# A change to a kernel

A Trainium2 kernel in raw Bass. Each change is traced through the code before it is run; then its result is given, and at the end why.

## The inputs

From the reference program:

~~~python
D_MODEL = 1024
BATCH = 1
SEQ = 512
DEPTH = 1
DEC_BATCH = 1
DEC_SEQ = 256
PAST_LEN = 128
MIX_W = D_MODEL
ATT_W = MIX_W // 2
ATT_HEADS = 4
ATT_V_DIM = ATT_W // ATT_HEADS
ATT_QK_DIM = ATT_V_DIM // 2
ROT_DIM = ATT_QK_DIM // 4
ROPE_THETA = 500000.0
Q_BLOCK = 128
M_W = MIX_W - ATT_W
M_HEADS = 4
M_HEAD_DIM = M_W // M_HEADS
M_CHUNK = 128
CONV_K = 5
N_GATES = 4 * M_HEADS
SPLITS = (ATT_W, ATT_W, ATT_W, M_W, M_W, M_W, M_W, N_GATES)
PROJ_W = sum(SPLITS)
SPLIT_AT = tuple(sum(SPLITS[:j + 1]) for j in range(len(SPLITS) - 1))
PEER_HEADS = 8
PEER_QDIM = 256
PEER_HALF = PEER_QDIM // 2
N_KEYS = 128
N_EXPERTS = N_KEYS * N_KEYS
PEER_TOPK = 16
PEER_BLOCK = 128
PLE_DIM = 256
EPS = 1e-6
kernel_name = "hymba_diffattn_mlstm_peer_encoder"
_drawn_inputs = setup_inputs
def setup_inputs(seed: int = 0) -> dict:
    key = jax.random.key(seed)
    ks = jax.random.split(key, 24)
    f32 = jnp.float32
    nrm = lambda k, shape, scale: jax.random.normal(k, shape, f32) * scale
    gain = lambda k, shape: 1.0 + 0.02 * jax.random.normal(k, shape, f32)
    f_bias = jnp.linspace(3.0, 6.0, M_HEADS, dtype=f32)
    zb = jnp.zeros((M_HEADS,), f32)
    gate_off = jnp.stack([zb, f_bias, zb, f_bias])
    gate_bias = (0.1 * jax.random.normal(ks[6], (DEPTH, 4, M_HEADS), f32) + gate_off).reshape(DEPTH, N_GATES)
    return {
        "x_prompt": nrm(ks[0], (BATCH, SEQ, D_MODEL), 1.0),
        "x_sample": nrm(ks[1], (DEC_BATCH, DEC_SEQ, D_MODEL), 1.0),
        "p_prompt": nrm(ks[2], (DEPTH, BATCH, SEQ, PLE_DIM), 1.0),
        "p_sample": nrm(ks[3], (DEPTH, DEC_BATCH, DEC_SEQ, PLE_DIM), 1.0),
        "norm_mix": gain(ks[4], (DEPTH, D_MODEL)),
        "w_in": nrm(ks[5], (DEPTH, D_MODEL, PROJ_W), D_MODEL ** -0.5),
        "gate_bias": gate_bias,
        "conv_qk": nrm(ks[7], (DEPTH, CONV_K, 2 * M_W), CONV_K ** -0.5),
        "lambda_qk": nrm(ks[8], (DEPTH, 4, ATT_QK_DIM), 0.1),
        "attn_gain": gain(ks[9], (DEPTH, ATT_V_DIM)),
        "mlstm_gain": gain(ks[10], (DEPTH, M_W)),
        "w_out": nrm(ks[11], (DEPTH, MIX_W, D_MODEL), MIX_W ** -0.5),
        "norm_ffn": gain(ks[12], (DEPTH, D_MODEL)),
        "peer_wq": nrm(ks[13], (DEPTH, D_MODEL, PEER_HEADS * PEER_QDIM), D_MODEL ** -0.5),
        "peer_subkeys": nrm(ks[14], (DEPTH, PEER_HEADS, 2, N_KEYS, PEER_HALF), PEER_HALF ** -0.5),
        "peer_u": nrm(ks[15], (DEPTH, N_EXPERTS, D_MODEL), D_MODEL ** -0.5),
        "peer_v": nrm(ks[16], (DEPTH, N_EXPERTS, D_MODEL), PEER_HEADS ** -0.5),
        "norm_ple": gain(ks[17], (DEPTH, D_MODEL)),
        "ple_w_gate": nrm(ks[18], (DEPTH, D_MODEL, D_MODEL), D_MODEL ** -0.5),
        "ple_w_proj": nrm(ks[19], (DEPTH, PLE_DIM, D_MODEL), PLE_DIM ** -0.5),
        "norm_final": gain(ks[20], (D_MODEL,)),
    }
def setup_inputs(seed=0):
    import zlib
    import numpy as np
    out = dict(_drawn_inputs(seed))
    spreads = {}
    factors = {'attn_gain': 9.719,
     'mlstm_gain': 8.529,
     'norm_ffn': 9.068,
     'norm_ple': 64.0,
     'norm_final': 8.674}
    for name, (base, spread) in spreads.items():
        noise = np.random.default_rng([zlib.crc32(name.encode()), seed]).standard_normal(out[name].shape)
        drawn = base * np.exp(spread * noise) if base else spread * noise
        out[name] = __import__('jax').numpy.asarray(drawn.astype(out[name].dtype))
    for name, factor in factors.items():
        out[name] = (out[name] * factor).astype(out[name].dtype)
    return out
~~~

## The kernel

This version passes the check below. Parts that the changes do not touch are left out, as marked.

~~~python
from contextlib import ExitStack
import concourse.bass as bass
from concourse import mybir
ALU = mybir.AluOpType
ACT = mybir.ActivationFunctionType
AX = mybir.AxisListType
F32 = mybir.dt.float32
U32 = mybir.dt.uint32
BF16 = mybir.dt.bfloat16
P = 128
D = 1024
DC = D // P
NT = 6
TOK = NT * P
SEQS = [(0, 4), (4, 2)]
H = 4
HALF = 8
QK = 64
NGATE = 16
PH = 8
K16 = 16
NSLOT = PH * K16
EPS = 1e-6
LAM_INIT = 0.2
# ... lines 25 to 41 stand in the diff
        def sb(name, shape, dt=F32):
# ... lines 43 to 49 stand in the diff
            for d in dims:
                n *= d
            assert at + n <= WORDS, (at, dims)
            v = arena[:, at:at + n]
            if len(dims) == 2:
                return v.rearrange("p (a b) -> p a b", a=dims[0])
            if len(dims) == 3:
                return v.rearrange("p (a b c) -> p a b c", a=dims[0], b=dims[1])
            return v
        X = view(0, NT, D)
        HT_AT = NT * D
        hT = view(HT_AT, DC, TOK)
        catT = hT
        W_AT = HT_AT + DC * TOK
        W = view(W_AT, 2, DC, 512)
        FREE = W_AT + 2 * DC * 512
# ... lines 66 to 68 left out
        at = FREE + 2 * H * (516 + 260)
# ... lines 70 to 98 left out
        uf = view(R1, 4, DC * NK)
        ubf = arena[:, R1 + 4 * D:R1 + 6 * D].bitcast(BF16)
        uh = [ubf[:, (2 * i) * D:(2 * i + 1) * D].rearrange("p (c n) -> p c n", c=DC) for i in range(2)]
        ul = [ubf[:, (2 * i + 1) * D:(2 * i + 2) * D].rearrange("p (c n) -> p c n", c=DC) for i in range(2)]
# ... lines 103 to 111 stand in the diff
        onehot = view(S_AT + 4096, NSLOT, K16)
        hn2 = view(S_AT, 2, D)
# ... lines 114 to 134 stand in the diff
        plp = view(O_AT + 1024, 2, 512)
        small = sb("small", [P, 1024])
        spos = [0]
        def tiny(*dims, dt=F32):
# ... lines 139 to 161 left out
        rstd = tiny(NT)
# ... lines 163 to 173 left out
        ars = tiny(NT * H)
        nmax = tiny(2, 2)
# ... lines 176 to 182 stand in the diff
            for d in dims:
# ... lines 184 to 190 stand in the diff
                v = v.rearrange("p (a b) -> p a b", a=dims[0])
# ... lines 192 to 203 stand in the diff
        bestv = peer_tiny(PH, K16)
        bestc = peer_tiny(PH, K16, dt=U32)
        rank_u = peer_tiny(NSLOT, dt=U32)
        rank = peer_tiny(NSLOT)
# ... lines 208 to 217 stand in the diff
        x_ready = [sem(f"x_ready{t}") for t in range(NT)]
        w_ready = [sem(f"w_ready{i}") for i in range(2)]
# ... lines 220 to 223 left out
        mk = sem("mk")
        N = {k: {e: sem(f"{k}_{e}") for e in ("ssq", "var", "rstd", "hn", "trans", "hT")}
# ... lines 226 to 248 left out
        x_split = sem("x_split")
        u_ready = [sem(f"u_ready{i}") for i in range(4)]
        uh_done, u_split = sem("uh_done"), sem("u_split")
        up_done = sem("up_done")
        gelu_done = sem("gelu_done")
        ga_out = [sem("ga_out0"), sem("ga_out1")]
        chosen, tab_trans, tab_done, gate_ready = sem("chosen"), sem("tab_trans"), sem("tab_done"), sem("gate_ready")
# ... lines 256 to 263 stand in the diff
        vl_done = sem("vl_done")
        act_done = sem("act_done")
        dn_done = sem("dn_done")
        add_done = sem("add_done")
# ... lines 268 to 273 left out
        def x_rows(t):
            src = x_a if t < 4 else x_b
            r = (t - seq_of(t)[0]) * P
            return src[r:r + P, :]
# ... lines 278 to 285 stand in the diff
            if not isinstance(value, int):
                eng.sem_inc(held[{nc.vector.engine: "dve", nc.gpsimd.engine: "pool", nc.scalar.engine: "act"}[eng.engine]], 1)
        w_blocks = [w_in[:, c:c + 512] for _, c in BLOCKS]
        w_blocks += [w_out[:, 512 * i:512 * i + 512] for i in range(2)]
# ... lines 290 to 301 left out
        def _(sp):
# ... lines 303 to 306 left out
            sp.dma_start(X[:, 0], x_rows(0)).then_inc(x_ready[0], 16)
            sp.dma_start(wbc, row_of(norm_mix)).then_inc(wbc_ready, 16)
            for t in range(1, NT):
                sp.dma_start(X[:, t], x_rows(t)).then_inc(x_ready[t], 16)
# ... lines 311 to 316 left out
            sp.dma_start(mgain, mlstm_gain).then_inc(consts_ready, 16)
# ... lines 318 to 323 left out
            for t in range(NT):
                sp.dma_start(X[:, t], x_rows(t)).then_inc(x_ready[t], 16)
            sp.wait_ge(att_done, NT * H)
            sp.wait_ge(cat_done, 2 * NT)
            sp.dma_start(wbc2, row_of(norm_ffn)).then_inc(wbc_ready, 16)
            sp.dma_start(subk, subkeysT).then_inc(subk_ready, 16)
# ... lines 330 to 332 left out
            sp.wait_ge(x_split, 2)
            with sp.Fori(0, NK // 4) as i:
# ... lines 335 to 352 stand in the diff
            sp.dma_start(pT[:, :, 512:TOK], pT_b.rearrange("(c p) n -> p c n", p=P)).then_inc(ple_ready, 16)
            sp.dma_start(wp, ple_w_proj.rearrange("(c p) n -> p c n", p=P)).then_inc(ple_ready, 16)
# ... lines 355 to 357 left out
            sp.dma_start(wbc2, row_of(norm_final)).then_inc(wbc_ready, 16)
# ... lines 359 to 366 left out
        def _(pool):
            g = nc.gpsimd
            g.memset(ident[:], 0.0).then_inc(mk, 1)
            g.iota(iota16, pattern=[[1, K16]], base=0, channel_multiplier=0,
                   allow_small_or_imprecise_dtypes=True).then_inc(mk, 1)
# ... lines 372 to 378 stand in the diff
            g.memset(preA[:, :, 514:516], 0.0).then_inc(made, 1)
            g.memset(preB[:, :, 0:2], 0.0).then_inc(made, 1)
# ... lines 381 to 388 stand in the diff
                                base=-row, pattern=[[0, P]], channel_multiplier=1).then_inc(made, 1)
            for h in range(H):
# ... lines 391 to 398 left out
                                        pattern=[[sign, P]], channel_multiplier=-sign).then_inc(w_mask, 1)
            for q in range(2 * PH):
# ... lines 401 to 422 stand in the diff
                for t in range(NT):
                    pe.wait_ge(N[k]["hn"], t + 1)
                    for half in range(2):
                        n = 2 * t + half
                        if n >= 2:
                            pe.wait_ge(N[k]["hT"], n - 1)
                        src = (hn if k == "mix" else hn2)[:, t % 2]
                        for c in range(4):
                            mm = nc.tensor.transpose(ps[:, half, c * P:(c + 1) * P],
                                                     src[:, (4 * half + c) * P:(4 * half + c + 1) * P], ident[:])
                        mm.then_inc(N[k]["trans"], 1)
            def contract(out, lhs, rhs, n=DC):
                for c in range(n):
                    mm = nc.tensor.matmul(out, lhs(c), rhs(c), start=(c == 0), stop=(c == n - 1))
# ... lines 437 to 439 left out
            pe.wait_ge(N["mix"]["hT"], 2 * NT)
            pe.wait_ge(consts_ready, 16 * 6)
            for kind in range(2):
                contract(ps[0:36, 2 + kind, :], lambda c: gw[:, c, kind, :], lambda c: hT[:, c, 0:512])
                contract(ps[0:36, 4 + kind, 0:256], lambda c: gw[:, c, kind, :],
                         lambda c: hT[:, c, 512:TOK]).then_inc(gates_done, 1)
# ... lines 446 to 452 left out
            def qk_transposes(u):
# ... lines 454 to 456 left out
                for c in range(4):
                    mm = nc.tensor.transpose(ps[:, 6 + u % 2, c * P:(c + 1) * P], stg[:, u % 2, c * P:(c + 1) * P], ident[:])
                mm.then_inc(qk_trans, 1)
            for n, (name, _) in enumerate(BLOCKS):
                pe.wait_ge(w_ready[n % 2], 16 * (n // 2 + 1))
                Wn = W[:, n % 2]
                if name in ("mq", "mk"):
                    for f in range(4):
                        for t0, nt in SEQS:
                            bank_free(grp)
                            mm = contract(ps[:, 2 + grp % 4, 0:nt * P], lambda c: Wn[:, c, f * P:(f + 1) * P],
# ... lines 468 to 470 left out
                else:
                    for t in range(NT):
                        bank_free(grp)
                        mm = contract(ps[:, 2 + grp % 4, :], lambda c: hT[:, c, t * P:(t + 1) * P], lambda c: Wn[:, c, :])
# ... lines 475 to 569 left out
            for i in range(2):
                n = NIN + i
                pe.wait_ge(w_ready[n % 2], 16 * (n // 2 + 1))
                for t in range(NT):
# ... lines 574 to 576 left out
                    mm = contract(ps[:, 2 + g % 4, :], lambda c: catT[:, c, t * P:(t + 1) * P], lambda c: W[:, n % 2, c, :])
# ... lines 578 to 581 left out
            for q in range(2 * PH):
# ... lines 583 to 587 left out
                for t0, nt in SEQS:
                    b = 2 + 2 * (q % 2) + (t0 > 0)
                    mm = contract(ps[:, b, 0:nt * P], lambda c: W[:, n % 2, c, (q % 4) * P:(q % 4 + 1) * P],
                                  lambda c: hT[:, c, t0 * P:(t0 + nt) * P])
                mm.then_inc(pq_done, 1)
                def score(q):
# ... lines 594 to 596 left out
                    for t in range(NT):
                        mm = nc.tensor.matmul(ps[:, 6 + t // 4, (t % 4) * P:(t % 4 + 1) * P], qT[:, q % 2, t * P:(t + 1) * P],
                                              subk[:, q, :], start=True, stop=True)
                    mm.then_inc(ps_done, 1)
# ... lines 601 to 603 left out
            pe.sem_inc(up_done, 2)
            pe.sem_inc(g_mm, 2)
            def up(n, k):
                pe.wait_ge(u_split, n + 5)
                pe.wait_ge(gelu_done, n + 1)
                for c in range(DC):
                    for w, x in ((uh, xh), (uh, xl), (ul, xh)):
                        for b in range(2):
                            mm = nc.tensor.matmul(ps[:, 2 * (k % 2) + b, 0:HALF_T], w[k % 2][:, c, :],
                                                  x[:, c, b * HALF_T:(b + 1) * HALF_T],
                                                  start=(c == 0 and w is uh and x is xh),
                                                  stop=(c == DC - 1 and w is ul))
                mm.then_inc(up_done, 1)
            def gate_matrices(n, k):
# ... lines 618 to 630 stand in the diff
            pe.wait_ge(x_split, 2)
# ... lines 632 to 661 stand in the diff
            pe.wait_ge(x_done, 1)
            norm_transposes("ple")
            pe.wait_ge(N["ple"]["hT"], 2 * NT)
# ... lines 665 to 676 left out
        def _(act):
            a = nc.scalar
            def norm(k):
                for t in range(NT):
# ... lines 681 to 685 left out
                    a.activation(j, X[:, t], ACT.Square, accum_out=ssq[:, t:t + 1]).then_inc(N[k]["ssq"], 1)
                act.wait_ge(N[k]["var"], 1)
                a.activation(rstd, var, ACT.Sqrt).then_inc(N[k]["rstd"], 1)
            def norm_copies(k):
                for n in range(2 * NT):
                    t, half = divmod(n, 2)
# ... lines 692 to 696 left out
            def qk_copy(u):
                act.wait_ge(qk_trans, u + 1)
                t, part = u % NT, u // NT
# ... lines 700 to 797 left out
            for t in range(NT):
# ... lines 799 to 802 left out
                for h in range(H):
                    ins = a.activation(catT[:, H + h, t * P:(t + 1) * P], ps[:, 1, h * P:(h + 1) * P], ACT.Copy,
                                       scale=mgain[:, h:h + 1])
                ins.then_inc(cat_done, 1)
# ... lines 807 to 809 left out
            for q in range(2 * PH):
# ... lines 811 to 813 left out
                a.activation(qT[:, q % 2, 0:512], ps[:, 2 + 2 * (q % 2), :], ACT.Copy)
                a.activation(qT[:, q % 2, 512:TOK], ps[:, 3 + 2 * (q % 2), 0:256], ACT.Copy).then_inc(pq_copied, 1)
            act.sem_inc(gelu_done, 2)
# ... lines 817 to 822 stand in the diff
                a.activation(gst_a[:, k % 2].rearrange("p (b n) -> p b n", b=2),
                             ps[:, 2 * (k % 2):2 * (k % 2) + 2, 0:HALF_T], ACT.Gelu).then_inc(gelu_done, 1)
                wait_for(act, gelu_done, n + 3)
                act.dma_start(scr_a[bass.ds(n, 1)].rearrange("o p n -> (o p) n"), gst_a[:, k % 2]).then_inc(ga_out[k % 2], 16)
            def gate_exps(t):
                wait_for(act, best_ready, t + 1)
                a.activation(gate, bestv.rearrange("p a b -> p (a b)"), ACT.Exp).then_inc(gate_e, 1)
            def load_scores(t):
                wait_for(act, chosen, t)
                act.dma_start(now, scr_s[bass.ds(t, 1)].rearrange("o p q n -> (o p) (q n)")).then_inc(now_ready, 16)
            for q in range(2):
# ... lines 834 to 867 stand in the diff
            for g in range(2 * NT):
# ... lines 869 to 875 left out
        def _(dve):
            v = nc.vector
            steps = [0]
            def link(ins):
                steps[0] += 1
                ins.then_inc(dve_step, 1)
                dve.wait_ge(dve_step, steps[0])
            def norm(k, gain, loads):
# ... lines 884 to 886 left out
                dve.wait_ge(N[k]["rstd"], 1)
                dve.wait_ge(wbc_ready, 16 * loads)
                for t in range(NT):
# ... lines 890 to 894 left out
                    v.scalar_tensor_tensor((hn if k == "mix" else hn2)[:, t % 2], X[:, t], rstd[:, t:t + 1], gain,
                                           ALU.mult, ALU.mult).then_inc(y_ready if k == "fin" else N[k]["hn"], 1)
# ... lines 897 to 960 left out
            KSCALE = float(P) ** -0.5
# ... lines 962 to 1024 left out
            for t in range(NT):
                for arr, r in ((att, ars), (mo, mrs)):
                    x = arr[:, t].rearrange("p (h n) -> p h n", h=H)
                    v.tensor_tensor(x, x, r[:, t * H:(t + 1) * H].unsqueeze(2).to_broadcast([P, H, P]),
                                    ALU.mult).then_inc(cnorm, 1)
            for g in range(2 * NT):
# ... lines 1031 to 1034 left out
                v.tensor_tensor(x, ps[:, 2 + g % 4, :], x, ALU.add).then_inc(out_added, 1)
            dve.wait_ge(out_added, 2 * NT)
            norm("ffn", wbc2, 2)
            for q in range(2 * PH):
                dve.wait_ge(ps_done, q + 1)
                if q >= 2:
                    dve.wait_ge(score_out[q % 2], 16 * (q // 2))
                v.tensor_copy(sst[:, q % 2, 0:4], ps[:, 6, :].rearrange("p (t n) -> p t n", t=4))
# ... lines 1043 to 1052 stand in the diff
                    k[0] += 1
                    ins.then_inc(topk_step, 1)
                    wait_for(dve, topk_step, t * TOPK_STEPS + k[0])
                def top16(vals, inds, src):
# ... lines 1057 to 1076 left out
                for shift, half, e in ((True, 0, e1), (False, 1, e2)):
# ... lines 1078 to 1084 left out
                    tlink(v.tensor_tensor(onehot, rank.unsqueeze(2).to_broadcast([P, NSLOT, K16]),
                                          iota16.unsqueeze(1).to_broadcast([P, NSLOT, K16]), ALU.is_equal))
                    yield
                    oh4 = onehot.rearrange("p (h j) r -> p h j r", h=PH)
                    tlink(v.tensor_tensor(oh4, oh4, topf[:, :, half].unsqueeze(2).to_broadcast([P, PH, K16, K16]), ALU.mult))
# ... lines 1090 to 1095 stand in the diff
                wait_for(dve, gate_e, t + 1)
                g3 = gate.rearrange("p (h n) -> p h n", h=PH)
                tlink(v.tensor_reduce(gsum, g3, AX.X, ALU.add))
                tlink(v.reciprocal(gsum, gsum))
# ... lines 1100 to 1192 stand in the diff
                dve.wait_ge(pg_sig, g + 1)
                if g >= 2:
                    dve.wait_ge(pp_used, g - 1)
                link(v.tensor_tensor(plp[:, g % 2], ps[:, 3 + 2 * (g % 2), :], sig[:, g % 2], ALU.mult))
                x = X[:, t, 512 * i:512 * i + 512]
                v.tensor_tensor(x, x, plp[:, g % 2], ALU.add).then_inc(pp_used, 1)
            dve.wait_ge(pp_used, 2 * NT)
            norm("fin", wbc2, 4)
def kernel(**inputs):
# ... lines 1202 to 1204 left out
    def arr(name):
        return np.ascontiguousarray(inputs[name])
# ... lines 1207 to 1211 left out
        for kind in range(2):
# ... lines 1213 to 1215 left out
    half = np.arange(0, 2 * HALF, 2, dtype=np.float32) / np.float32(2 * HALF)
# ... lines 1217 to 1219 left out
    arrays = {
# ... lines 1221 to 1224 left out
        "conv_w": arr("conv_qk")[0].T.reshape(2 * H, P, 5).transpose(1, 0, 2),
        "lambda_qk": arr("lambda_qk")[0], "attn_gain": arr("attn_gain")[0][:, None],
# ... lines 1227 to 1233 stand in the diff
    arrays = {k: np.ascontiguousarray(a) for k, a in arrays.items()}
    nc = bacc.Bacc("TRN2", target_bir_lowering=False, num_devices=1)
    args = [nc.dram_tensor(k, a.shape, mybir.dt.from_np(a.dtype), kind="ExternalInput").ap() for k, a in arrays.items()]
# ... lines 1237 to 1240 left out
~~~

## The check

Each version is built for the chip and then run in the instruction-level simulator with its race detector on. The run must end, and the outputs must be finite and agree with the reference within bounds. A version can fail by a data race, a semaphore race, a deadlock, NaN or inf, wrong values, a read of memory that it has not written, or a refusal by the build. The simulator fills memory that was never written with NaN and refuses most reads of bytes that still belong to an earlier tile.

## Change 1, to the kernel above

~~~diff
--- before.py
+++ after.py
@@ -25,17 +25,22 @@
 NEG = -3.0e38
 NK = 128
 TU = 8
-HALF_T = TOK // 2
+ND = NT - 1
+DTOK = ND * P
+HALF_T = DTOK // 2
+UNITS = P // TU
+RING = 2
+TAIL_ROWS = 6
+NBANK = 5
 GRP = 4
 NGRP = NK // GRP
-U_FIRST = 2
+U_FIRST = 4
 TOPK_STEPS = 48 + 2 + 25 + 10 + 1 + 2
-TABLE_STEPS = 5
 BLOCKS = [("mq", 1536), ("mk", 2048), ("mv", 2560), ("mo", 3072), ("aq", 0), ("ak", 512), ("av", 1024)]
 GATE0 = 3584
 NIN = len(BLOCKS)
 def hymba_layer(nc, x_a, x_b, pT_a, pT_b, norm_mix, w_in, gate_w, gate_b, conv_w, lambda_qk, attn_gain,
-                mlstm_gain, w_out, norm_ffn, peer_wq, subkeysT, uT, peer_v, norm_ple,
+                mlstm_gain, w_out, norm_ffn, peer_wq, subkeysT, uT, peer_u, peer_v, norm_ple,
                 ple_w_gate, ple_w_proj, norm_final, rope, y_a, y_b):
     ctx = ExitStack()
     with ctx:
@@ -43,7 +48,7 @@
             return ctx.enter_context(nc.sbuf_tensor(name, shape, dt))
         def sem(name):
             return ctx.enter_context(nc.semaphore(name))
-        WORDS = 48300
+        WORDS = 48640
         arena = sb("arena", [P, WORDS])
         def view(at, *dims):
             n = 1
@@ -103,9 +108,9 @@
         G_AT = R1 + 6 * D
         gst = view(G_AT, NK, P)
         X_AT = G_AT + NK * P
-        xbf = arena[:, X_AT:X_AT + DC * TOK].bitcast(BF16)
-        xh = xbf[:, 0:DC * TOK].rearrange("p (c n) -> p c n", c=DC)
-        xl = xbf[:, DC * TOK:2 * DC * TOK].rearrange("p (c n) -> p c n", c=DC)
+        xbf = arena[:, X_AT:X_AT + DC * DTOK].bitcast(BF16)
+        xh = xbf[:, 0:DC * DTOK].rearrange("p (c n) -> p c n", c=DC)
+        xl = xbf[:, DC * DTOK:2 * DC * DTOK].rearrange("p (c n) -> p c n", c=DC)
         S_AT = X_AT + DC * TOK
         now = view(S_AT, 2 * PH * P)
         cand = view(S_AT + 2048, PH, K16 * K16)
@@ -114,21 +119,25 @@
         junk2 = view(S_AT + 2 * D, D)
         wbc2 = view(S_AT + 3 * D, D)
         O_AT = S_AT + 6144
-        obf = arena[:, O_AT:O_AT + 4096].bitcast(BF16)
-        oh = [obf[:, i * 4096:(i + 1) * 4096].rearrange("p (t a n) -> p t a n", t=TU, a=4) for i in range(2)]
-        gst_a = view(O_AT + 4096, 2, TOK)
+        oh = view(O_AT, 2 * TU, 2, NK)
+        gst_a = view(O_AT + 4096, 2, DTOK)
+        E_AT = O_AT + 4096 + 2 * DTOK
+        xn = view(E_AT, D)
+        rows = [view(E_AT + D, D), view(X_AT + DC * DTOK, D)]
+        assert E_AT + 2 * D <= WORDS
         subk = view(O_AT, 2 * PH, P)
         qT = view(O_AT + 2048, 2, TOK)
         sst = view(O_AT + 3584, 2, NT, P)
-        assert O_AT + 4096 + 2 * TOK <= WORDS
+        assert X_AT + DC * DTOK + D <= S_AT
         vf = view(G_AT, 2, GRP, D)
         vbf = arena[:, G_AT + 2 * GRP * D:G_AT + 4 * GRP * D].bitcast(BF16).rearrange(
             "p (s a k n) -> p s a k n", s=2, a=2, k=GRP)
-        af = view(X_AT, 2, GRP, TOK)
-        gf = view(X_AT + 2 * GRP * TOK, 2, GRP, TOK)
-        abf = arena[:, O_AT:O_AT + 2 * GRP * TOK].bitcast(BF16).rearrange(
+        af = [view(at, GRP, DTOK) for at in (S_AT, X_AT)]
+        gf = [view(at + GRP * DTOK, GRP, DTOK) for at in (S_AT, X_AT)]
+        assert X_AT + 2 * GRP * DTOK <= X_AT + DC * DTOK
+        abf = arena[:, O_AT:O_AT + 2 * GRP * DTOK].bitcast(BF16).rearrange(
             "p (s a k n) -> p s a k n", s=2, a=2, k=GRP)
-        assert O_AT + 2 * GRP * TOK <= WORDS
+        assert O_AT + 2 * GRP * DTOK <= E_AT
         pT = view(X_AT, 2, TOK)
         wp = view(X_AT + 2 * TOK, 2, D)
         sig = view(O_AT, 2, 512)
@@ -176,7 +185,7 @@
         z = tiny(2, 2)
         rz = tiny(2)
         nl = tiny(1)
-        pk = sb("pk", [P, 2800])
+        pk = sb("pk", [P, 2740])
         kp = [0]
         def peer_tiny(*dims, dt=F32):
             n = 1
@@ -184,7 +193,7 @@
                 n *= d
             v = pk[:, kp[0]:kp[0] + n]
             kp[0] += n
-            assert kp[0] <= 2800
+            assert kp[0] <= 2740
             if dt != F32:
                 v = v.bitcast(dt)
             if len(dims) == 2:
@@ -192,12 +201,6 @@
             elif len(dims) == 3:
                 v = v.rearrange("p (a b c) -> p a b c", a=dims[0], b=dims[1])
             return v
-        def pk_bf16(*dims):
-            n = 1
-            for d in dims:
-                n *= d
-            v = peer_tiny(n // 2).bitcast(BF16)
-            return v.rearrange("p (a b) -> p a b", a=dims[0]) if len(dims) == 2 else v
         topv = peer_tiny(PH, 2, K16)
         topi = peer_tiny(PH, 2, K16, dt=U32)
         topf = peer_tiny(PH, 2, K16)
@@ -208,10 +211,14 @@
         e1 = peer_tiny(NSLOT)
         e2 = peer_tiny(NSLOT)
         gate = peer_tiny(NSLOT)
-        eT = pk_bf16(5, P)
-        rest = peer_tiny(2, P)
+        eT = peer_tiny(3, P)
         iota_f = peer_tiny(NK)
-        iota_b = pk_bf16(NK)
+        idx = peer_tiny(NSLOT, dt=U32)
+        idx_now = peer_tiny(RING, dt=U32)
+        gate0 = peer_tiny(NSLOT)
+        dots = peer_tiny(NSLOT)
+        coef = peer_tiny(NSLOT)
+        dots_now = peer_tiny(UNITS)
         gsum = peer_tiny(PH)
         iota16 = peer_tiny(K16)
         ps = ctx.enter_context(nc.psum_tensor("ps", [P, 8, 512], F32))
@@ -256,8 +263,13 @@
         oh_ready = sem("oh_ready")
         g_mm, g_evac = sem("g_mm"), sem("g_evac")
         g_out = sem("g_out")
-        x_done, weighed, table_step = sem("x_done"), sem("weighed"), sem("table_step")
+        x_done, weighed = sem("x_done"), sem("weighed")
         held = {e: sem(f"held_{e}") for e in ("dve", "pool", "act")}
+        idx_ready, idx_staged = sem("idx_ready"), sem("idx_staged")
+        row_ready = [sem("row_ready0"), sem("row_ready1")]
+        row_used = sem("row_used")
+        dots_copied, dots_done, coef_gelu, coef_done, xn_done = (sem(n) for n in (
+            "dots_copied", "dots_done", "coef_gelu", "coef_done", "xn_done"))
         v_ready = [sem("v_ready0"), sem("v_ready1")]
         ga_ready = [sem("ga_ready0"), sem("ga_ready1")]
         vh_done = sem("vh_done")
@@ -278,8 +290,8 @@
         def row_of(w):
             return w.rearrange("(a n) -> a n", a=1).to_broadcast([P, D])
         scr_s = nc.dram_tensor("scr_scores", (NT, P, 2 * PH, P), F32, kind="Internal").ap()
-        scr_a = nc.dram_tensor("scr_gelu", (NK, P, TOK), F32, kind="Internal").ap()
-        scr_g = nc.dram_tensor("scr_gates", (NK, P, TOK), F32, kind="Internal").ap()
+        scr_a = nc.dram_tensor("scr_gelu", (NK, P, DTOK), F32, kind="Internal").ap()
+        scr_g = nc.dram_tensor("scr_gates", (NK, P, DTOK), F32, kind="Internal").ap()
         v_rows = peer_v.rearrange("(a b) d -> a b d", b=NK)
         def wait_for(eng, signal, value):
             eng.wait_ge(signal, value)
@@ -335,18 +347,27 @@
                 for k in range(4):
                     sp.wait_ge(u_split, i * 4 + k + 1)
                     sp.dma_start(uf[:, k], uT[bass.ds(i * 4 + k, 1)].rearrange("o p n -> (o p) n")).then_inc(u_ready[k], 16)
-            sp.wait_ge(g_out, 16 * NT + 16)
+            def load_v(g, b):
+                sp.wait_ge(vl_done, g * GRP + GRP)
+                sp.dma_start(vf[:, b], v_rows[:, bass.ds(g * GRP, GRP), :]).then_inc(v_ready[b], 16)
+            def load_weights(g, b):
+                sp.wait_ge(act_done, g * GRP + GRP)
+                sp.dma_start(af[b], scr_a[bass.ds(g * GRP, GRP)].rearrange("k p n -> p k n")).then_inc(ga_ready[b], 16)
+                sp.dma_start(gf[b], scr_g[bass.ds(g * GRP, GRP)].rearrange("k p n -> p k n")).then_inc(ga_ready[b], 16)
+            sp.wait_ge(g_out, 16 * ND + 16)
+            load_v(0, 0)
+            load_v(1, 1)
+            for b in range(2):
+                sp.wait_ge(ga_out[b], 16 * GRP // 2 + 16)
+            load_weights(0, 0)
+            sp.wait_ge(up_done, NK + 2)
             for b in range(2):
                 sp.wait_ge(ga_out[b], 16 * NK // 2 + 16)
-            sp.wait_ge(up_done, NK + 2)
-            with sp.Fori(0, NGRP // 2) as i:
+            load_weights(1, 1)
+            with sp.Fori(1, NGRP // 2) as i:
                 for b in range(2):
-                    k2 = i * (2 * GRP) + b * GRP
-                    sp.wait_ge(vl_done, k2 + GRP)
-                    sp.dma_start(vf[:, b], v_rows[:, bass.ds(k2, GRP), :]).then_inc(v_ready[b], 16)
-                    sp.wait_ge(act_done, k2 + GRP)
-                    sp.dma_start(af[:, b], scr_a[bass.ds(k2, GRP)].rearrange("k p n -> p k n")).then_inc(ga_ready[b], 16)
-                    sp.dma_start(gf[:, b], scr_g[bass.ds(k2, GRP)].rearrange("k p n -> p k n")).then_inc(ga_ready[b], 16)
+                    load_v(i * 2 + b, b)
+                    load_weights(i * 2 + b, b)
             sp.wait_ge(x_done, 1)
             sp.dma_start(wbc2, row_of(norm_ple)).then_inc(wbc_ready, 16)
             sp.dma_start(pT[:, :, 0:512], pT_a.rearrange("(c p) n -> p c n", p=P)).then_inc(ple_ready, 16)
@@ -372,7 +393,6 @@
             g.iota(iota_f, pattern=[[1, NK]], base=0, channel_multiplier=0,
                    allow_small_or_imprecise_dtypes=True).then_inc(mk, 1)
             pool.wait_ge(mk, 3)
-            g.tensor_copy(iota_b, iota_f).then_inc(mk, 1)
             g.affine_select(out=ident[:], in_=ident[:], compare_op=ALU.not_equal, fill=1.0, base=0,
                             pattern=[[-1, P]], channel_multiplier=1).then_inc(made, 1)
             g.memset(preA[:, :, 0:2], 0.0).then_inc(made, 1)
@@ -381,8 +401,9 @@
             g.memset(preB[:, :, 258:260], 0.0).then_inc(made, 1)
             g.memset(vm[:, :, :, P:P + 1], 1.0).then_inc(made, 1)
             pool.wait_ge(N["mix"]["hn"], NT)
+            pool.sem_inc(row_used, RING)
             g.memset(sel, 0.0).then_inc(mk, 1)
-            pool.wait_ge(mk, 5)
+            pool.wait_ge(mk, 4)
             for i in range(2 * H):
                 row = 32 * (i // H) + i % H
                 g.affine_select(out=sel[:, i], in_=sel[:, i], compare_op=ALU.not_equal, fill=-1.0,
@@ -401,22 +422,42 @@
                 pool.wait_ge(ps_copied, q + 1)
                 pool.dma_start(scr_s[:, :, q].rearrange("t p n -> p t n"), sst[:, q % 2]).then_inc(score_out[q % 2], 16)
             pool.sem_inc(u_split, 4)
-            with pool.Fori(0, NK // 4) as i:
+            def split_u(i, k):
+                n = i * 4 + k
+                wait_for(pool, u_ready[k], i * 16 + 16)
+                wait_for(pool, up_done, n + 1)
+                src = uf[:, k].rearrange("p (c n) -> p c n", c=DC)
+                g.tensor_copy(uh[k % 2], src).then_inc(uh_done, 1)
+                wait_for(pool, uh_done, n + 1)
+                g.tensor_tensor(ul[k % 2], src, uh[k % 2], ALU.subtract).then_inc(u_split, 1)
+            def gather(table, r, slot, first):
+                wait_for(pool, row_used, r + 1)
+                g.tensor_copy(idx_now[:, slot:slot + 1], idx[:, bass.ds(r - first, 1)]).then_inc(idx_staged, 1)
+                wait_for(pool, idx_staged, r + 1)
+                g.indirect_dma_start(out=rows[slot], out_offset=None, in_=table,
+                                     in_offset=bass.IndirectOffsetOnAxis(ap=idx_now[:, slot:slot + 1], axis=0),
+                                     ).then_inc(row_ready[slot], 16)
+            with pool.Fori(0, U_FIRST) as i:
                 for k in range(4):
-                    n = i * 4 + k
-                    wait_for(pool, u_ready[k], i * 16 + 16)
-                    wait_for(pool, up_done, n + 1)
-                    src = uf[:, k].rearrange("p (c n) -> p c n", c=DC)
-                    g.tensor_copy(uh[k % 2], src).then_inc(uh_done, 1)
-                    wait_for(pool, uh_done, n + 1)
-                    g.tensor_tensor(ul[k % 2], src, uh[k % 2], ALU.subtract).then_inc(u_split, 1)
+                    split_u(i, k)
+            pool.wait_ge(idx_ready, 1)
+            with pool.Fori(0, ND * UNITS // 4) as i:
+                for k in range(4):
+                    split_u(i + U_FIRST, k)
+                    gather(peer_u, i * 4 + k, k % 2, 0)
+            with pool.Fori(0, NK // 4 - U_FIRST - ND * UNITS // 4) as i:
+                for k in range(4):
+                    split_u(i + (U_FIRST + ND * UNITS // 4), k)
+                    for j in ((0, 1), (2, 3), (4,), (5,))[k]:
+                        gather(peer_u, i * TAIL_ROWS + (ND * UNITS + j), j % 2, 0)
             pool.sem_inc(vl_done, 2 * GRP)
             with pool.Fori(0, NGRP // 2) as i:
                 for b in range(2):
                     for k in range(GRP):
-                        n = i * (2 * GRP) + b * GRP + k
+                        n = i * (2 * GRP) + (b * GRP + k)
                         wait_for(pool, vh_done, n + 1)
                         g.tensor_tensor(vbf[:, b, 1, k], vf[:, b, k], vbf[:, b, 0, k], ALU.subtract).then_inc(vl_done, 1)
+                        gather(peer_v, n + NSLOT, k % 2, NSLOT)
         @block.tensor
         def _(pe):
             def norm_transposes(k):
@@ -618,13 +659,12 @@
                 pe.wait_ge(oh_ready, n + 1)
                 pe.wait_ge(g_evac, n + 1)
                 for i in range(TU):
-                    for part in range(3):
-                        mm = nc.tensor.matmul(ps[:, 4 + 2 * (k % 2) + i // 4, (i % 4) * P:(i % 4 + 1) * P],
-                                              oh[k % 2][:, i, 0, :], oh[k % 2][:, i, 1 + part, :],
-                                              start=(part == 0), stop=(part == 2))
+                    s = TU * (k % 2) + i
+                    mm = nc.tensor.matmul(ps[:, 4 + 2 * (k % 2) + i // 4, (i % 4) * P:(i % 4 + 1) * P],
+                                          oh[:, s, 0], oh[:, s, 1], start=True, stop=True)
                 mm.then_inc(g_mm, 1)
             def turn_tables(t):
-                pe.wait_ge(gate_ready, t + 1)
+                pe.wait_ge(gate_ready, t + 2)
                 for i, e in enumerate((e1, e2, gate)):
                     mm = nc.tensor.transpose(ps[:, 4, i * P:(i + 1) * P], e, ident[:])
                 mm.then_inc(tab_trans, 1)
@@ -632,30 +672,30 @@
             with pe.Fori(0, U_FIRST) as i:
                 for k in range(4):
                     up(i * 4 + k, k)
-            with pe.Fori(0, NT) as t:
+            with pe.Fori(0, ND) as t:
                 pe.wait_ge(g_evac, t * 16 + 2)
                 turn_tables(t)
-                with pe.Fori(0, P // TU // 4) as i:
+                with pe.Fori(0, UNITS // 4) as i:
                     for k in range(4):
                         up(t * 16 + i * 4 + (k + 4 * U_FIRST), k)
                         gate_matrices(t * 16 + i * 4 + k, k)
-            with pe.Fori(U_FIRST + 4 * NT, NK // 4) as i:
+            with pe.Fori(U_FIRST + 4 * ND, NK // 4) as i:
                 for k in range(4):
                     up(i * 4 + k, k)
             pe.wait_ge(gelu_done, NK + 2)
-            pe.wait_ge(g_evac, NT * 16 + 2)
-            pe.sem_inc(dn_done, 4 * NT)
+            pe.wait_ge(g_evac, ND * UNITS + 2)
+            pe.sem_inc(dn_done, 4 * ND)
             with pe.Fori(0, NGRP // 2) as i:
                 for b in range(2):
                     pe.wait_ge(vl_done, i * (2 * GRP) + (b * GRP + 3 * GRP))
                     pe.wait_ge(act_done, i * (2 * GRP) + (b * GRP + 3 * GRP))
-                    for o in range(2 * NT):
+                    for o in range(2 * ND):
                         t, half = divmod(o, 2)
-                        n = i * (4 * NT) + (b * 2 * NT + o)
-                        pe.wait_ge(add_done, n + 9)
+                        n = i * (4 * ND) + (b * 2 * ND + o)
+                        pe.wait_ge(add_done, n + (2 * ND - NBANK + 1))
                         for k in range(GRP):
                             for pa, pv in ((0, 0), (0, 1), (1, 0)):
-                                mm = nc.tensor.matmul(ps[:, (b * 2 * NT + o) % 8, :], abf[:, b, pa, k, t * P:(t + 1) * P],
+                                mm = nc.tensor.matmul(ps[:, o % NBANK, :], abf[:, b, pa, k, t * P:(t + 1) * P],
                                                       vbf[:, b, pv, k, half * 512:half * 512 + 512],
                                                       start=(k == 0 and pa + pv == 0), stop=(k == GRP - 1 and pa == 1))
                         mm.then_inc(dn_done, 1)
@@ -817,6 +857,13 @@
             for b in range(2):
                 act.sem_inc(ga_out[b], 16)
             act.sem_inc(g_out, 16)
+            act.sem_inc(g_evac, 2)
+            def evacuate(n, k, i):
+                wait_for(act, g_mm, n + 3)
+                for b in range(2):
+                    ins = a.activation(gst[:, :, bass.ds(i * (4 * TU) + (TU * k + 4 * b), 4)].rearrange("p k t -> p t k"),
+                                       ps[:, 4 + 2 * (k % 2) + b, :].rearrange("p (t k) -> p t k", t=4), ACT.Copy)
+                ins.then_inc(g_evac, 1)
             def gelu(n, k, pairs):
                 wait_for(act, ga_out[k % 2], pairs * 16 + 16)
                 wait_for(act, up_done, n + 3)
@@ -834,34 +881,47 @@
                 act.wait_ge(score_out[q], 16 * PH)
             act.wait_ge(x_split, 2)
             act.dma_start(now, scr_s[0].rearrange("p q n -> p (q n)")).then_inc(now_ready, 16)
-            gate_exps(0)
-            with act.Fori(0, U_FIRST) as i:
-                for k in range(4):
-                    gelu(i * 4 + k, k, i * 2 + k // 2)
-            QT = P // TU // 4
+            for part in range(2):
+                with act.Fori(part * U_FIRST // 2, (part + 1) * U_FIRST // 2) as i:
+                    for k in range(4):
+                        gelu(i * 4 + k, k, i * 2 + k // 2)
+                gate_exps(part)
+                if part == 0:
+                    load_scores(1)
+            QT = UNITS // 4
             def tile_gelus(t, more):
                 if more:
-                    load_scores(t + 1)
+                    load_scores(t + 2)
+                wait_for(act, g_out, t * 16 + 16)
                 for lo, hi in ((0, QT - 1), (QT - 1, QT)):
                     with act.Fori(lo, hi) as i:
                         for k in range(4):
                             gelu(t * 16 + i * 4 + (k + 4 * U_FIRST), k, t * 8 + i * 2 + (k // 2 + 2 * U_FIRST))
+                            evacuate(t * 16 + i * 4 + k, k, i)
                     if more and lo == 0:
-                        gate_exps(t + 1)
+                        gate_exps(t + 2)
                 wait_for(act, g_evac, t * 16 + 18)
                 act.dma_start(scr_g[:, :, bass.ds(t * P, P)].rearrange("k p n -> p k n"), gst).then_inc(g_out, 16)
-            with act.Fori(0, NT - 1) as t:
+            with act.Fori(0, ND - 1) as t:
                 tile_gelus(t, True)
-            tile_gelus(NT - 1, False)
-            with act.Fori(U_FIRST + 4 * NT, NK // 4) as i:
+            tile_gelus(ND - 1, False)
+            def first_part_of_v(i, b):
+                wait_for(act, v_ready[b], i * 16 + 16)
+                for k in range(GRP):
+                    a.activation(vbf[:, b, 0, k], vf[:, b, k], ACT.Copy).then_inc(vh_done, 1)
+            with act.Fori(U_FIRST + 4 * ND, NK // 4 - 1) as i:
                 for k in range(4):
                     gelu(i * 4 + k, k, i * 2 + k // 2)
-            with act.Fori(0, NGRP // 2) as i:
+            first_part_of_v(0, 0)
+            for k in range(4):
+                gelu(NK - 4 + k, k, NK // 2 - 2 + k // 2)
+            act.wait_ge(dots_done, 1)
+            a.activation(coef, dots, ACT.Gelu).then_inc(coef_gelu, 1)
+            first_part_of_v(0, 1)
+            with act.Fori(1, NGRP // 2) as i:
                 for b in range(2):
-                    wait_for(act, v_ready[b], i * 16 + 16)
-                    wait_for(act, dn_done, i * (4 * NT) + (b + 1) * 2 * NT)
-                    for k in range(GRP):
-                        a.activation(vbf[:, b, 0, k], vf[:, b, k], ACT.Copy).then_inc(vh_done, 1)
+                    wait_for(act, dn_done, i * (4 * ND) + (b + 1) * 2 * ND)
+                    first_part_of_v(i, b)
             act.wait_ge(x_done, 1)
             norm("ple")
             norm_copies("ple")
@@ -1043,10 +1103,11 @@
                 v.tensor_copy(sst[:, q % 2, 4:6], ps[:, 7, 0:256].rearrange("p (t n) -> p t n", t=2)).then_inc(ps_copied, 1)
                 if q == 1:
                     dve.wait_ge(N["ffn"]["hT"], 2 * NT)
-                    v.tensor_copy(xh, hT).then_inc(x_split, 1)
+                    v.tensor_copy(xh, hT[:, :, P:TOK]).then_inc(x_split, 1)
                     dve.wait_ge(x_split, 1)
-                    v.tensor_tensor(xl, hT, xh, ALU.subtract).then_inc(x_split, 1)
-            dve.wait_ge(mk, 4)
+                    v.tensor_tensor(xl, hT[:, :, P:TOK], xh, ALU.subtract).then_inc(x_split, 1)
+                    v.scalar_tensor_tensor(xn, X[:, 0], rstd[:, 0:1], wbc2, ALU.mult, ALU.mult).then_inc(xn_done, 1)
+            dve.wait_ge(mk, 3)
             def choose(t):
                 k = [0]
                 def tlink(ins):
@@ -1090,6 +1151,9 @@
                     yield
                     tlink(v.tensor_reduce(e, onehot, AX.X, ALU.add))
                     yield
+                if isinstance(t, int) and t == 0:
+                    link(v.scalar_tensor_tensor(rank, e1, float(NK), e2, ALU.mult, ALU.add))
+                    v.tensor_copy(idx, rank).then_inc(idx_ready, 1)
                 tlink(v.tensor_copy(gsum, bestv[:, :, 0]))
                 v.tensor_tensor(bestv, bestv, gsum.unsqueeze(2).to_broadcast([P, PH, K16]), ALU.subtract).then_inc(best_ready, 1)
                 yield "exp"
@@ -1100,93 +1164,108 @@
                 (v.tensor_tensor(g3, g3, gsum.unsqueeze(2).to_broadcast([P, PH, K16]), ALU.mult)).then_inc(gate_ready, 1)
                 assert k[0] == TOPK_STEPS, k[0]
             def tables(t):
-                k = [0]
-                def tlink(ins):
-                    k[0] += 1
-                    ins.then_inc(table_step, 1)
-                    wait_for(dve, table_step, t * TABLE_STEPS + k[0])
                 wait_for(dve, tab_trans, t + 1)
-                v.tensor_copy(eT[:, 0:2].rearrange("p a n -> p (a n)"), ps[:, 4, 0:2 * P])
-                g = ps[:, 4, 2 * P:3 * P]
-                tlink(v.tensor_copy(eT[:, 2], g))
-                tlink(v.tensor_tensor(rest[:, 0], g, eT[:, 2], ALU.subtract))
-                tlink(v.tensor_copy(eT[:, 3], rest[:, 0]))
-                tlink(v.tensor_tensor(rest[:, 1], rest[:, 0], eT[:, 3], ALU.subtract))
-                tlink(v.tensor_copy(eT[:, 4], rest[:, 1]))
-                assert k[0] == TABLE_STEPS
+                v.tensor_copy(eT.rearrange("p a n -> p (a n)"), ps[:, 4, 0:3 * P]).then_inc(tab_done, 1)
+                wait_for(dve, tab_done, t + 1)
+            def dot(pairs, r, col):
+                wait_for(dve, row_ready[r % 2], pairs * 16 + 16)
+                x = rows[r % 2]
+                v.tensor_tensor_reduce(x, x, xn, 1.0, 0.0, ALU.mult, ALU.add, dots_now[:, col:col + 1]).then_inc(row_used, 1)
+            def keep_dots(at, n, used, turn):
+                wait_for(dve, row_used, used)
+                v.tensor_copy(dots[:, bass.ds(at, n)], dots_now[:, 0:n]).then_inc(dots_copied, 1)
+                wait_for(dve, dots_copied, turn + 1)
             def build(n, j):
                 wait_for(dve, g_mm, n + 1)
                 for i in range(TU):
-                    col = TU * j + i
-                    v.tensor_scalar(oh[j % 2][:, i, 0, :], iota_b, eT[:, 0, col:col + 1], None, ALU.is_equal)
-                    for part in range(3):
-                        ins = v.tensor_scalar(oh[j % 2][:, i, 1 + part, :], iota_b, eT[:, 1, col:col + 1],
-                                              eT[:, 2 + part, col:col + 1], ALU.is_equal, ALU.mult)
+                    col, s = TU * j + i, TU * (j % 2) + i
+                    v.tensor_scalar(oh[:, s, 0], iota_f, eT[:, 0, col:col + 1], None, ALU.is_equal)
+                    ins = v.tensor_scalar(oh[:, s, 1], iota_f, eT[:, 1, col:col + 1], eT[:, 2, col:col + 1],
+                                          ALU.is_equal, ALU.mult)
                 ins.then_inc(oh_ready, 1)
-            def evacuate(n, j):
-                wait_for(dve, g_mm, n + 3)
-                for b in range(2):
-                    col = TU * j + 4 * b
-                    ins = v.tensor_copy(gst[:, :, col:col + 4].rearrange("p k t -> p t k"),
-                                        ps[:, 4 + 2 * (j % 2) + b, :].rearrange("p (t k) -> p t k", t=4))
-                ins.then_inc(g_evac, 1)
             def tile_gates(t, following):
                 tables(t)
                 steps = following
-                for j in range(P // TU + 1):
-                    if j < P // TU:
-                        build(t * 16 + j, j)
-                    if j == 1:
-                        wait_for(dve, g_out, t * 16 + 16)
-                    if j >= 1:
-                        evacuate(t * 16 + j - 1, j - 1)
-                    if steps is not None and 1 <= j:
-                        for _ in range(4 if j < 12 else 100):
-                            if next(steps, "end") in ("exp", "end") and j < 13:
-                                break
-            v.sem_inc(g_evac, 2)
+                at_exp, left = False, 4
+                for j in range(P // TU):
+                    build(t * 16 + j, j)
+                    dot(t * 8 + j // 2, j, j)
+                    while steps is not None and j >= 1 and (at_exp is False or j == 13):
+                        stop = next(steps, "end")
+                        left -= 1
+                        at_exp = at_exp or stop == "exp"
+                        if stop == "end" or (j < 12 and left == 0) or (at_exp and j < 13):
+                            break
+                    left = 4
+                keep_dots(t * UNITS, UNITS, t * UNITS + (UNITS + 2), t)
+            dve.wait_ge(xn_done, 1)
             for _ in choose(0):
                 pass
-            with dve.Fori(0, NT - 1) as t:
-                tile_gates(t, choose(t + 1))
-            tile_gates(NT - 1, None)
+            dve.wait_ge(gate_ready, 1)
+            link(v.tensor_copy(gate0, gate))
+            for _ in choose(1):
+                pass
+            with dve.Fori(0, ND - 1) as t:
+                tile_gates(t, choose(t + 2))
+            tile_gates(ND - 1, None)
+            with dve.Fori(0, NK // 4 - U_FIRST - ND * UNITS // 4) as i:
+                for j in range(TAIL_ROWS):
+                    dot(i * (TAIL_ROWS // 2) + (ND * UNITS // 2 + j // 2), j, j)
+                keep_dots(i * TAIL_ROWS + ND * UNITS, TAIL_ROWS, i * TAIL_ROWS + (ND * UNITS + TAIL_ROWS + 2), i + ND)
+            v.memset(rz, 0.0).then_inc(dots_done, 1)
             v.sem_inc(act_done, 2 * GRP)
-            v.sem_inc(add_done, 16)
-            wait_for(dve, gelu_done, NK + 2)
+            v.sem_inc(add_done, 2 * ND)
             def weigh(n, b, k, i):
                 if k == 0:
                     wait_for(dve, ga_ready[b], i * 32 + 32)
-                    wait_for(dve, dn_done, i * (4 * NT) + (b + 1) * 2 * NT)
-                x = af[:, b, k]
-                v.tensor_tensor(x, x, gf[:, b, k], ALU.mult).then_inc(weighed, 1)
+                x = af[b][:, k]
+                v.tensor_tensor(x, x, gf[b][:, k], ALU.mult).then_inc(weighed, 1)
                 dve.wait_ge(weighed, n * 2 + 1)
                 v.tensor_copy(abf[:, b, 0, k], x).then_inc(weighed, 1)
                 dve.wait_ge(weighed, n * 2 + 2)
                 v.tensor_tensor(abf[:, b, 1, k], x, abf[:, b, 0, k], ALU.subtract).then_inc(act_done, 1)
-            def add_banks(n0, b, outs):
+            def add_banks(n0, outs):
                 for o in outs:
                     t, half = divmod(o, 2)
-                    dve.wait_ge(dn_done, n0 + (o + 1 + 4 * NT))
-                    dve.wait_ge(add_done, n0 + (o + 5))
-                    x = X[:, t, half * 512:half * 512 + 512]
-                    v.tensor_tensor(x, ps[:, (b * 2 * NT + o) % 8, :], x, ALU.add).then_inc(add_done, 1)
+                    dve.wait_ge(dn_done, n0 + (o + 1 + 4 * ND))
+                    dve.wait_ge(add_done, n0 + (o + 1))
+                    x = X[:, t + 1, half * 512:half * 512 + 512]
+                    v.tensor_tensor(x, ps[:, o % NBANK, :], x, ALU.add).then_inc(add_done, 1)
+            def add_row(pairs, n, k):
+                wait_for(dve, row_ready[k % 2], pairs * 16 + 16)
+                wait_for(dve, row_used, n + (NSLOT + 2))
+                v.scalar_tensor_tensor(X[:, 0], rows[k % 2], coef[:, bass.ds(n, 1)], X[:, 0],
+                                       ALU.mult, ALU.add).then_inc(row_used, 1)
+            OUTS = ((0, 1, 2), (3, 4, 5), (6, 7), (8, 9))
             def group(i, b, more):
                 for k in range(GRP):
                     if more:
                         if b == 0:
+                            if k == 0:
+                                wait_for(dve, dn_done, i * (4 * ND) + 4 * ND)
                             weigh(i * (2 * GRP) + (GRP + k), 1, k, i)
                         else:
+                            if k == 0:
+                                wait_for(dve, dn_done, i * (4 * ND) + 6 * ND)
                             weigh(i * (2 * GRP) + (2 * GRP + k), 0, k, i + 1)
-                    add_banks(i * (4 * NT) + b * 2 * NT, b, range(3 * k, 3 * k + 3))
+                    add_row(i * GRP + (b * GRP // 2 + k // 2 + NSLOT // 2), i * (2 * GRP) + (b * GRP + k), k)
+                    add_banks(i * (4 * ND) + b * 2 * ND, OUTS[k])
             for k in range(GRP):
                 weigh(k, 0, k, 0)
+            dve.wait_ge(coef_gelu, 1)
+            v.tensor_tensor(coef, coef, gate0, ALU.mult).then_inc(coef_done, 1)
+            dve.wait_ge(coef_done, 1)
+            dve.wait_ge(gelu_done, NK + 2)
+            for b in range(2):
+                dve.wait_ge(ga_out[b], 16 * NK // 2 + 16)
             with dve.Fori(0, NGRP // 2 - 1) as i:
                 group(i, 0, True)
                 group(i, 1, True)
             group(NGRP // 2 - 1, 0, True)
             group(NGRP // 2 - 1, 1, False)
-            dve.wait_ge(add_done, NGRP * 2 * NT + 16)
-            v.memset(junk2[:, 0:1], 0.0).then_inc(x_done, 1)
+            dve.wait_ge(add_done, NGRP * 2 * ND + 2 * ND)
+            dve.wait_ge(row_used, 2 * NSLOT + 2)
+            v.memset(rz, 0.0).then_inc(x_done, 1)
             norm("ple", wbc2, 3)
             for g in range(2 * NT):
                 i, t = divmod(g, NT)
@@ -1227,7 +1306,8 @@
         "mlstm_gain": arr("mlstm_gain")[0].reshape(H, P).T,
         "w_out": arr("w_out")[0], "norm_ffn": arr("norm_ffn")[0], "peer_wq": arr("peer_wq")[0],
         "subkeysT": arr("peer_subkeys")[0].reshape(2 * PH, P, P).transpose(2, 0, 1),
-        "uT": arr("peer_u")[0].reshape(NK, NK, DC, P).transpose(1, 3, 2, 0).reshape(NK, P, DC * NK), "peer_v": arr("peer_v")[0], "norm_ple": arr("norm_ple")[0],
+        "uT": arr("peer_u")[0].reshape(NK, NK, DC, P).transpose(1, 3, 2, 0).reshape(NK, P, DC * NK),
+        "peer_u": arr("peer_u")[0], "peer_v": arr("peer_v")[0], "norm_ple": arr("norm_ple")[0],
         "ple_w_gate": arr("ple_w_gate")[0], "ple_w_proj": arr("ple_w_proj")[0],
         "norm_final": arr("norm_final"), "rope": rope,
     }
~~~

### Trace

1. Diff in order.
- Constants: ND=5, DTOK=640, HALF_T=320, UNITS=16, RING=2, TAIL_ROWS=6, NBANK=5, U_FIRST=4. `peer_u` becomes an argument.
- Arena 48300 to 48640 words. `xh`/`xl` shrink to 640 columns; `oh` becomes fp32 `[16,2,128]`. New `xn`, `rows`; `af`/`gf` move to S_AT (slot 0) and X_AT (slot 1).
- `pk` 2800 to 2740: `eT` fp32, `iota_b` and `rest` gone; new `idx`, `idx_now`, `gate0`, `dots`, `coef`, `dots_now`.
- New semaphores, `table_step` removed; scratch DRAM narrowed to 640.
- SP: `load_v`/`load_weights`, the first two groups peeled. Pool: `split_u`, `gather`; `mk` counts drop by one.
- PE: one fp32 matmul per token, ND tiles, banks `o % NBANK`. ACT: takes over `evacuate`, peels the first v groups, computes `coef`.
- DVE: `xn`, `idx`, `dot`, `keep_dots`, `add_row`, new value-phase counts.
- Host: passes `peer_u`.

2. Does `pk` fit? topv, topi, topf 768; bestv to gate, seven of 128, 896 (1664); eT 384 (2048); iota_f 128 (2176); idx 128, idx_now 2 (2306); gate0, dots, coef 384 (2690); dots_now 16, gsum 8, iota16 16: 2730, within 2740. Total SBUF grows by 1360 - 240 = 1120 bytes; some of the other allocations are not shown, so the full total cannot be formed.

3. Do the new views collide? Relative to O_AT: `oh` 0–4096, `gst_a` 4096–5376, `xn` 5376–6400, `rows[0]` 6400–7424. `sst` ends at 5120, below `xn`, so writing `xn` at q=1 is clear of live scores. `rows[1]` is X_AT+5120 to S_AT, just after the smaller `xl`. `af[1]`/`gf[1]` end at X_AT+5120. `abf` slot 0 is O_AT+0–2560, slot 1 2560–5120; only slot 1 meets `gst_a`.

4. Is `xn` built from live data? It uses `X[:, 0]`, `rstd` and `wbc2` after `norm("ffn")`. `now` covers S_AT+0–2048 and `wbc2` is 3072–4096. `cand` later covers `wbc2`, but DVE holds `dve.wait_ge(xn_done, 1)` before `choose(0)`.

5. The `mk` counts: ident, iota16, iota_f give 3; sel gives 4. `wait_ge(mk, 4)` and DVE's 3 agree with that.

6. Gather ring. Pool starts `row_used` at 2. r=0 waits 1, r=1 waits 2, r=2 waits 3, which is dot 0 finished with slot 0. The same wait protects `idx_now`, as dot r follows gather r's 16 increments. Middle, r=80 (tail i=0, j=0): waits 81, so dot 78 is done. Tail pairs are 3i+40+j//2, equal to r//2. Trips: 32-4-20=8, times 6 rows, plus 80, gives 128. Value phase n=0: r=128 waits 129 = 2+127, dot 126, the previous user of slot 0. Each slot has its own semaphore and at most one gather in flight, so the partial-increment hazard the Trainium skill describes for DMA semaphores does not arise.

7. Are `dots` complete? `keep_dots` for t waits 16t+18 = 2+16(t+1); the tail waits 6i+88 = 2+80+6(i+1). The copy is awaited through `dots_copied` at turn t or i+5, before the columns are reused. `idx` is read by Pool after `idx_ready`; its source `rank` is linked, and the arithmetic e1·128+e2 stays below 16384. It matches both `v_rows` (`(a b) d`) and the `uT` layout.

8. Tile tables. PE turns tile t+1's choices after `gate_ready >= t+2`. `choose(t+2)` overwrites e1/e2/gate only after `tables(t)` has awaited `tab_trans`. `gate0` is copied and linked before `choose(1)` lets ACT overwrite `gate`. Bank 4: PE transposes after `g_evac >= 16t+2`, and the first gate matmul waits for a build after `tab_done`.

9. Can ACT and DVE deadlock now that ACT evacuates? ACT evacuates units 0–11, then `gate_exps(t+2)` waits for `best_ready`. DVE reaches "exp" no later than j=12: build 12 needs gate matrices 10, done. Dot 12 needs split 28, hence up 26 (2+27=29), hence gelu 24: all before unit 11's evacuation. At j=13 build needs matrices 11 and dot needs up 27, both available; `gate_e` then arrives. Units 12–15 follow. Progress is assured.

10. `gst` reuse: the DVE wait on `g_out` went away, but ACT has `wait_for(act, g_out, t * 16 + 16)` before the tile's first evacuation, and `g_evac >= 16t+18` before the store. Columns are 32i+8k+4b, the right token columns.

11. Peeled start. ACT does gelus to 123, then waits `v_ready[0]`. SP's `load_v(0,0)` needs Pool's `vl_done` 8, after split 127. Split 127 waits `up_done` 128, so up 125, which waits `gelu_done` 126 = 2+124. Satisfied by gelu 123, exactly. Pool's last tail gathers need only DVE dots. No cycle. `vf` lies over `gst`, covered by `g_out` 96.

12. Early `load_weights(0,0)`: S_AT is free once `act_done` starts at 8, after the last choose; `ga_out` 48 covers two stores per slot. `load_weights(1,1)` overwrites `xh` after `up_done` 130. DVE fills `abf` slot 0 while `gst_a` is still busy, which is disjoint; slot 1 follows the full `ga_out` waits.

13. Value phase, group (0,0). Pool's gather n=2 waits `row_used` 131, which is add_row 0. PE waits `vl_done` 12, so subtract 3, behind gather 2. DVE issues add_row 0 before `add_banks(0..2)`, so the suspected cycle opens there. Group (0,1): PE needs `vl_done` 16, behind gather 6, which waits 135 = 130+5, add_row 4, again ahead of the banks. Its weigh(8) needs `act_done` 12 and `vl_done` 12, both reached. The last group is the same without weigh.

14. Bank counts. PE waits n+6 against initial 10: out 5 needs 11, the add from bank 0. DVE waits `dn_done` n0+o+21 against initial 20, and `add_done` n0+o+1, the add ten earlier into the same X slice. `abf` slot 1 waits 20i+20, slot 0 20i+30; ACT waits 30 and 40 at i=1. Final: 320+10=330 and `row_used` 258=2+256.

15. Numbers: `coef` is gelu(dots) times `gate0`, token on partitions, accumulated into `X[:, 0]`; the other five tiles use `X[:, t + 1]`. fp32 one-hot products replace the three-way bf16 split without loss. `tensor_tensor_reduce` works in place on operands starting at partition 0.

16. Weighing: no fault was found. The riskiest access is Pool's gather into `rows[slot]` across the switch from dots to add_rows; `wait_for(pool, row_used, r + 1)` closes it, and add_row standing before `add_banks` keeps it live. What remains uncertain is the unprinted SBUF total and left-out lines. Forecast: it should pass.

Verdict before the run: it passes the check (chance of passing: 80 in 100).

### Result

The version passed the check.

## Why change 1 passed

A near version deadlocked:

~~~text
DeadlockException: Deadlock detected!
simulate(): machine quiescent with 44 timeline(s) still parked — deadlock:
  core 0 I-3331: parked on SemWait { wait: SyncWait { sync_type: semaphore, id: 199, ant_name: Some("gelu_done"), wait_mode: sem_ge_reg, wait_value: None, wait_reg: Some("PE_tmp_3328") }, receive_overhead_ns: 29 }
  core 0 I-3348: park
~~~

From that version to this one:

~~~diff
--- before.py
+++ after.py
@@ -910,8 +910,10 @@
                 for k in range(GRP):
                     a.activation(vbf[:, b, 0, k], vf[:, b, k], ACT.Copy).then_inc(vh_done, 1)
-            first_part_of_v(0, 0)
-            with act.Fori(U_FIRST + 4 * ND, NK // 4) as i:
+            with act.Fori(U_FIRST + 4 * ND, NK // 4 - 1) as i:
                 for k in range(4):
                     gelu(i * 4 + k, k, i * 2 + k // 2)
+            first_part_of_v(0, 0)
+            for k in range(4):
+                gelu(NK - 4 + k, k, NK // 2 - 2 + k // 2)
             act.wait_ge(dots_done, 1)
             a.activation(coef, dots, ACT.Gelu).then_inc(coef_gelu, 1)
~~~

The riskiest place is where ACT's first value-phase copies meet its last gelus. `first_part_of_v(0, 0)` waits on `v_ready[0]`. SP's `load_v(0, 0)` waits for `vl_done` 4, and the first increments come from Pool's `pool.sem_inc(vl_done, 2 * GRP)`, which stands after every `split_u`. Split 127 waits for `up_done` 128 = 2+126, so up 125, which waits for `gelu_done` 126 = 2+124.

`with act.Fori(U_FIRST + 4 * ND, NK // 4 - 1) as i:` issues gelus through 123 before that wait, exactly enough. Ups 126 and 127 follow once ACT goes on.

In the near version the copies stood before that loop, after gelu 95: `gelu_done` stopped at 98, up 98 needed 99, `up_done` stopped at 100 and split 100 needed 101. So `vl_done` never came, and ACT waited for ever.

The message shows a wait on `gelu_done` through `PE_tmp_3328`; it is likely up 98's, since the value is not printed and the other parked entries are cut off. The deciding rule is that an engine in order must not wait for something that depends on its own later instructions; it comes from the code's semaphore counts.

On a chip. No chip run of this version is shown, and a pass in the simulator leaves that open.

The trace in hindsight. Step 11 decided it: it followed `v_ready[0]` back through Pool and PE to `gelu_done` 126 and found gelu 123 exactly enough, the margin the near version lacked. One number there is false: "needs Pool's `vl_done` 8". `load_v(0, 0)` waits for `g * GRP + GRP` = 4, and 8 belongs to `load_v(1, 1)`; the single increment of 8 meets both, so the conclusion stands. Step 16 named the gather ring as the riskiest access, but its counts in steps 6 and 13 recount correctly. The pass settles that the SBUF total, which step 2 could not form, fits.

To carry over. When work of the next phase is pulled forward on an in-order engine, trace its wait back through every engine and count how many of that engine's own earlier increments it needs; here the wait had to stand after gelu 123.
